# A change to a kernel

A Trainium2 kernel in raw Bass. Each change is traced through the code before it is run; then its result is given, and at the end why.

## The inputs

From the reference program:

~~~python
D_MODEL = 1024
BATCH = 1
SEQ = 1024
DEPTH = 1
PLE_DIM = 256
EPS = 1e-6
RG_WIDTH = 512
RG_BLOCKS = 8
RG_BLOCK_DIM = RG_WIDTH // RG_BLOCKS
RG_CONV = 4
RG_C = 8.0
FOX_HEADS = 8
FOX_HEAD_DIM = 64
FOX_WIDTH = FOX_HEADS * FOX_HEAD_DIM
FOX_QBLOCK = 128
FOX_F_BIAS = 3.0
ML_HEADS = 4
ML_HEAD_DIM = 128
ML_WIDTH = ML_HEADS * ML_HEAD_DIM
ML_CHUNK = 128
ML_F_BIAS = 3.0
MIX_WIDTH = RG_WIDTH + FOX_WIDTH + ML_WIDTH
IN_SIZES = (RG_WIDTH, RG_WIDTH,
            FOX_WIDTH, FOX_WIDTH, FOX_WIDTH, FOX_HEADS, FOX_WIDTH,
            ML_WIDTH, ML_WIDTH, ML_WIDTH, ML_HEADS, ML_HEADS, ML_WIDTH, ML_WIDTH)
IN_WIDTH = sum(IN_SIZES)
kernel_name = "hybrid_rglru_fox_mlstm_parallel_heads"
_drawn_inputs = setup_inputs
def setup_inputs(seed: int = 0) -> dict:
    key = jax.random.key(seed)
    ks = jax.random.split(key, 20)
    def nrm(k, shape, scale):
        return scale * jax.random.normal(k, shape, jnp.float32)
    u = jax.random.uniform(ks[10], (DEPTH, RG_WIDTH), jnp.float32, minval=0.9, maxval=0.999)
    a0 = u ** (1.0 / RG_C)
    rg_lambda = jnp.log(a0) - jnp.log1p(-a0)
    return {
        "x": nrm(ks[0], (BATCH, SEQ, D_MODEL), 1.0),
        "p": nrm(ks[1], (DEPTH, BATCH, SEQ, PLE_DIM), 1.0),
        "norm_g": 1.0 + nrm(ks[2], (DEPTH, D_MODEL), 0.02),
        "w_in": nrm(ks[3], (DEPTH, D_MODEL, IN_WIDTH), D_MODEL ** -0.5),
        "rg_conv_w": nrm(ks[4], (DEPTH, RG_CONV, RG_WIDTH), RG_CONV ** -0.5),
        "rg_conv_b": nrm(ks[5], (DEPTH, RG_WIDTH), 0.01),
        "rg_wa": nrm(ks[6], (DEPTH, RG_BLOCKS, RG_BLOCK_DIM, RG_BLOCK_DIM), RG_BLOCK_DIM ** -0.5),
        "rg_ba": nrm(ks[7], (DEPTH, RG_WIDTH), 0.01),
        "rg_wx": nrm(ks[8], (DEPTH, RG_BLOCKS, RG_BLOCK_DIM, RG_BLOCK_DIM), RG_BLOCK_DIM ** -0.5),
        "rg_bx": nrm(ks[9], (DEPTH, RG_WIDTH), 0.01),
        "rg_lambda": rg_lambda,
        "fox_b_f": FOX_F_BIAS + nrm(ks[11], (DEPTH, FOX_HEADS), 0.5),
        "fox_q_g": 1.0 + nrm(ks[12], (DEPTH, FOX_HEAD_DIM), 0.02),
        "fox_k_g": 1.0 + nrm(ks[13], (DEPTH, FOX_HEAD_DIM), 0.02),
        "ml_b_i": nrm(ks[14], (DEPTH, ML_HEADS), 0.5),
        "ml_b_f": ML_F_BIAS + nrm(ks[15], (DEPTH, ML_HEADS), 0.5),
        "w_out": nrm(ks[16], (DEPTH, MIX_WIDTH, D_MODEL), (MIX_WIDTH ** -0.5) * ((2 * DEPTH) ** -0.5)),
        "ple_norm_g": 1.0 + nrm(ks[17], (DEPTH, D_MODEL), 0.02),
        "w_ple_gate": nrm(ks[18], (DEPTH, D_MODEL, D_MODEL), D_MODEL ** -0.5),
        "w_ple": nrm(ks[19], (DEPTH, PLE_DIM, D_MODEL), 0.5 * PLE_DIM ** -0.5),
    }
def setup_inputs(seed=0):
    import zlib
    import numpy as np
    out = dict(_drawn_inputs(seed))
    spreads = {}
    factors = {'rg_conv_b': 4.632,
     'rg_ba': 64.0,
     'rg_bx': 64.0,
     'fox_b_f': 25.064,
     'fox_q_g': 8.0,
     'fox_k_g': 8.0,
     'ml_b_f': 21.477,
     'ple_norm_g': 64.0}
    for name, (base, spread) in spreads.items():
        noise = np.random.default_rng([zlib.crc32(name.encode()), seed]).standard_normal(out[name].shape)
        drawn = base * np.exp(spread * noise) if base else spread * noise
        out[name] = __import__('jax').numpy.asarray(drawn.astype(out[name].dtype))
    for name, factor in factors.items():
        out[name] = (out[name] * factor).astype(out[name].dtype)
    return out
~~~

## The kernel

This version passes the check below. Parts that the changes do not touch are left out, as marked.

~~~python
from contextlib import ExitStack
import concourse.bass as bass
from concourse import mybir
ALU = mybir.AluOpType
ACT = mybir.ActivationFunctionType
AX_X = mybir.AxisListType.X
F32 = mybir.dt.float32
FR = mybir.dt.float32r
P = 128
S = 1024
D = 1024
KD = D // P
HALF = 512
SB = S // P
PLE = 256
KP = PLE // P
EPS = 1e-6
KB = 1024
RG_W, FOX_W, ML_W = 512, 512, 512
FOX_H, FOX_D = 8, 64
ML_H = 4
CH = 128
NC = S // CH
CV = 130
RG_C = 8.0
NEG = -3.0e38
C_RX, C_RG = 0, 512
C_FQ, C_FK, C_FV, C_FF, C_FG = 1024, 1536, 2048, 2560, 2568
C_MQ, C_MK, C_MV, C_MI, C_MF, C_MO, C_MG = 3080, 3592, 4104, 4616, 4620, 4624, 5136
UNIT = {
# ... lines 31 to 35 left out
TURNS = 4
FIRST = {None: 0, "F": 1, "M": 1 + TURNS * len(UNIT["F"]), "R": 1 + TURNS * (len(UNIT["F"]) + len(UNIT["M"]))}
BLOCKS = FIRST["R"] + TURNS * len(UNIT["R"])
BEFORE_ML, BEFORE_RG, UNITS = TURNS, 2 * TURNS, 3 * TURNS
YB = (RG_W + FOX_W + ML_W) // P
SPLIT_ROWS = YB + KD + KP
FOX_ROW = RG_W // P
def spread(total, weights):
    return [total * sum(weights[:n + 1]) // sum(weights) for n in range(len(weights))]
FOX_LEAD = 24
FOX_WEIGHTS = [1, 1, 1, 1, 3, 3, 3, 3] * 2
FOX_EARLY = [1, 1, 2, 2]
PARAMS = 13
FA, FD = 13, 8
MA, MD = 16, 21
RA, RD = 17, 20
def ngroups(t):
    return sum(i % SB // 4 + 1 for i in range(t))
def uses(kind, turn, b):
    slot = UNIT[kind][b][1]
    n = 0
    for k in "FMR":
        mine = sum(1 for _, s in UNIT[k] if s == slot)
        if k == kind:
            return n + mine * turn + sum(1 for _, s in UNIT[k][:b + 1] if s == slot)
        n += mine * TURNS
def hybrid(nc, x, p, norm_g, w_in, conv_w, conv_b, wa, ba, wx, bx, lam, fox_b_f, q_g, k_g, ml_b_i, ml_b_f,
           w_out, ple_g, w_gate, w_ple, out):
    ctx = ExitStack()
    with ctx:
        BASE = 16512
        top = nc.sbuf_usable_end
        arena = ctx.enter_context(nc.sbuf_tensor("arena", [P, (top - BASE - 96) // 4], F32))
        def at(name, shape, dt, off):
            size = 4
            for n in shape[1:]:
                size *= n
            assert BASE + off + size <= top, (name, off, size)
            return nc.alloc_sbuf_tensor_at(name, shape, dt, offset=BASE + off)
        def sem(name):
            return ctx.enter_context(nc.semaphore(name))
        uh = at("uh", [P, KD, S], FR, 0)
        ul = at("ul", [P, KD, S], FR, 32 * KB)
        W0 = 64 * KB
# ... lines 80 to 82 left out
        Y = 100 * KB
        yt = at("yt", [P, 12, S], F32, Y)
        Y1, Y2, Y0 = Y, Y + 16 * KB, Y + 32 * KB
        C = Y + 48 * KB
# ... lines 87 to 91 left out
        prm = at("prm", [P, 96], F32, C + 2560)
# ... lines 93 to 95 left out
        SC = C + 4096
        zst = [at(f"zst{i}", [P, S], F32, SC + 4 * KB * i) for i in range(5)]
        S1 = SC + 20 * KB
        xt = at("xt", [P, SB, D], F32, Y)
        junk = at("junk", [P, 2, D], F32, S1 + 8 * KB)
        wgraw = at("wgraw", [P, KD, 16], F32, S1)
        wgh = at("wgh", [P, KD, 96], FR, S1 + 1 * KB)
        wgl = at("wgl", [P, KD, 96], FR, S1 + 4 * KB)
        xb = at("xb", [P, S], F32, Y1)
        ex = at("ex", [P, S], F32, Y1 + 4 * KB)
# ... lines 106 to 110 left out
        dl = at("dl", [P, S], F32, Y2 + 12 * KB)
        rm = at("rm", [P, S], F32, S1 + 24 * KB)
        crow = at("crow", [64, S], FR, S1 + 8 * KB)
        mc = at("mc", [P, NC], F32, S1 + 32 * KB)
        vhl = at("vhl", [P, SB, 2, P], FR, Y0)
        qb = [at(f"qb{i}", [P, S], FR, Y0 + (8 + 4 * i) * KB) for i in range(2)]
        pr = [at(f"pr{i}", [P, S], F32, Y2 + 4 * KB * i) for i in range(2)]
        og = at("og", [P, S], F32, Y2 + 8 * KB)
        ot = at("ot", [P, S], F32, Y2 + 12 * KB)
        qs = [at(f"qs{i}", [P, S], FR, S1 + 4 * KB * i) for i in range(2)]
        ka = [at(f"ka{i}", [P, S], FR, S1 + 4 * KB * (2 + i)) for i in range(2)]
        kb = [at(f"kb{i}", [P, S], FR, S1 + 4 * KB * (4 + i)) for i in range(2)]
        pt = at("pt", [P, SB, 2 * P], FR, S1 + 24 * KB)
        rq = [at(f"rq{i}", [P, S], F32, S1 + (24 + 4 * i) * KB) for i in range(2)]
        SM = S1 + 32 * KB
        oc = at("oc", [P, 2 * P], F32, SM + 64 + 1024)
        sm = at("sm", [P, 16], F32, SM + 64 + 2048)
        qth, qtl, kth, ktl = [at(n, [P, S], FR, S1 + 4 * KB * i) for i, n in enumerate(("qth", "qtl", "kth", "ktl"))]
        vhl2 = at("vhl2", [P, NC, 2 * CV], FR, S1 + 16 * KB)
        vh2, vl2 = vhl2[:, :, 0:CV], vhl2[:, :, CV:]
        eg = at("eg", [P, NC, CH], F32, S1 + 24 * KB + 256)
        hn = at("hn", [P, NC, CV], F32, S1 + 24 * KB + 256)
        kwh = at("kwh", [P, NC, P], FR, S1 + 28 * KB + 512)
        ucol = at("ucol", [P, NC, 4], F32, S1 + 35 * KB)
        dec = at("dec", [P, NC], F32, S1 + 35 * KB + 128)
        den = at("den", [P, NC], F32, S1 + 35 * KB + 192)
        kwl = at("kwl", [P, NC, P], FR, Y0)
        sch = at("sch", [P, S], FR, Y0 + 4 * KB)
# ... lines 139 to 142 left out
        ti2 = [at(f"ti{i}", [P, CV], F32, Y0 + 12 * KB + 544 * (5 + i)) for i in range(2)]
        xc, tr, ti, tt, l1, l2, tg = [at(n, [P, S], F32, S1 + 4 * KB * i) for i, n in
                                      enumerate(("xc", "tr", "ti", "tt", "l1", "l2", "tg"))]
        wad = at("wad", [P, 2, P], F32, S1 + 33 * KB)
        rcol = at("rcol", [P, 8], F32, S1 + 35 * KB + 256)
        wo = at("wo", [P, 12, 2, D], FR, 0)
        raw = zst[2:4]
        ysh = [at("ysh0", [P, HALF], FR, 96 * KB), at("ysh1", [P, HALF], FR, SC)]
        ysl = [at("ysl0", [P, HALF], FR, 98 * KB), at("ysl1", [P, HALF], FR, SC + 2 * KB)]
        ht = at("ht", [P, SB, D], F32, S1)
# ... lines 153 to 162 left out
        ps = [ctx.enter_context(nc.psum_tensor(f"ps{i}", [P, 2 * HALF], F32)) for i in range(4)]
# ... lines 164 to 166 left out
        c_dram = nc.dram_tensor("c_scratch", [FOX_H, 2, S], F32).ap()
        g_dram = nc.dram_tensor("g_scratch", [ML_H, S], F32).ap()
        wl_dram = nc.dram_tensor("wl_scratch", [ML_H, NC], F32).ap()
# ... lines 170 to 179 left out
        s_wh, s_ws = sem("w_hi_ready"), sem("w_split")
        s_z, s_ze = sem("z_half_done"), sem("z_half_saved")
        s_ga, s_gd, s_gm = sem("gate_act"), sem("gate_dve"), sem("gate_memsets")
# ... lines 183 to 186 left out
        s_fa, s_fd = sem("fox_prep_act"), sem("fox_prep_dve")
        s_ms, s_vt = sem("fox_meansq"), sem("fox_v_transposed")
        s_on, s_ck = sem("fox_ones_ready"), sem("fox_c_loaded")
        s_vh, s_vl = sem("fox_v_hi"), sem("fox_v_lo")
        s_og = sem("fox_gate_ready")
# ... lines 192 to 216 left out
        def blocks(kind, turn):
            n = len(UNIT[kind])
            return [(FIRST[kind] + n * turn + b, slot, c0 + P * turn) for b, (c0, slot) in enumerate(UNIT[kind])]
        @block.sync
        def _(sp):
            for i in range(SB):
                sp.dma_start(xt[:, i, :], x[0, i * P:(i + 1) * P, :]).then_inc(s_x[i], 16)
                if i == 3:
                    with nc.allow_non_contiguous_dma(reason="small parameter columns"):
                        sp.dma_start(prm[:, 0:8], norm_g.rearrange("l (k p) -> (l p) k", p=P)).then_inc(s_ng, 16)
            with nc.allow_non_contiguous_dma(reason="small parameter columns"):
                def col(c, n, src):
                    sp.dma_start(prm[:, c:c + n], src.rearrange("l (k p) -> (l p) k", p=P)).then_inc(s_par, 16)
                sp.dma_start(wgraw[:, :, 0:8], w_cols[:, :, C_FF:C_FF + 8]).then_inc(s_wgd, 16)
                sp.dma_start(wgraw[:, :, 8:16], w_cols[:, :, C_MI:C_MI + 8]).then_inc(s_wgd, 16)
# ... lines 232 to 242 left out
                for h in range(2):
                    sp.dma_start(prm[64 * h:64 * h + 64, 48:49], q_g.rearrange("l d -> d l")).then_inc(s_par, 16)
                    sp.dma_start(prm[64 * h:64 * h + 64, 49:50], k_g.rearrange("l d -> d l")).then_inc(s_par, 16)
            def load_blocks(kind, turn):
                for b, (B, slot, col) in enumerate(blocks(kind, turn)):
                    if not (isinstance(B, int) and B < 3):
                        sp.wait_ge(s_ws, B - 2)
                    sp.dma_start(wraw[slot][:, :, :], w_cols[:, :, bass.ds(col, P)]).then_inc(s_wd[slot], 16)
            def load_gates(r):
                if isinstance(r, int):
                    sp.wait_ge(s_rz, 1)
                else:
                    sp.wait_ge(s_rg, 4 * r)
                for gate, w in enumerate((wa, wx)):
                    for b in range(2):
                        sp.dma_start(wad[64 * b:64 * b + 64, gate, 64 * b:64 * b + 64],
                                     w[0, bass.ds(2 * r + b, 1), :, :].rearrange("o c d -> (o c) d")).then_inc(s_rw, 16)
# ... lines 260 to 267 left out
            def load_rows(src, n):
                for b in range(2):
                    if not isinstance(n, int) or n:
                        sp.wait_ge(s_ow, 2 * n + b - 1)
                    sp.dma_start(raw[b][:, :], src(b)).then_inc(s_od[b], 16)
# ... lines 273 to 287 left out
            with sp.Fori(0, SB) as i:
                sp.wait_ge(s_fin, i + 1)
                sp.dma_start(out[0, bass.ds(i * P, P), :], ht[:, bass.ds(i, 1), :].rearrange("p o d -> p (o d)"))\
                    .then_inc(s_out, 16)
            sp.wait_ge(s_out, 16 * SB)
        @block.gpsimd
        def _(g):
# ... lines 295 to 320 left out
            last.then_inc(s_wg, 1)
            def clear_rows():
                g.wait_ge(s_xT, 16)
                g.memset(rw[:, :], 0.0).then_inc(s_gm, 1)
                for h in range(2):
                    g.memset(qb[h][:, :].bitcast(F32), 0.0).then_inc(s_gm, 1)
                    g.memset(kb[h][:, :].bitcast(F32), 0.0).then_inc(s_gm, 1)
            def split(kind, turn):
                for b, (B, slot, _) in enumerate(blocks(kind, turn)):
                    g.wait_ge(s_wd[slot], 16 * uses(kind, turn, b))
                    if not (isinstance(B, int) and B < 3):
                        g.wait_ge(s_z, 2 * (B - 1))
                    g.tensor_tensor(tick[:, 2:3], tick[:, 0:1], tick[:, 1:2], ALU.add)
                    g.tensor_copy(wh[slot][:, :, :], wraw[slot][:, :, :]).then_inc(s_wh, 1)
                    g.wait_ge(s_wh, B)
                    g.tensor_tensor(wl[slot][:, :, :], wraw[slot][:, :, :], wh[slot][:, :, :],
                                    ALU.subtract).then_inc(s_ws, 1)
                    if isinstance(B, int) and B == 2:
                        clear_rows()
            for kind in "FMR":
                split(kind, 0)
                with g.Fori(1, TURNS) as turn:
                    split(kind, turn)
        @block.tensor
        def _(pe):
# ... lines 346 to 360 left out
            def run(steps, n):
                for _ in range(n):
                    if next(steps, 0) == 0:
                        break
# ... lines 365 to 385 left out
            run(first, 48)
            pe.wait_ge(s_ga, 10)
            for half in range(2):
                bank = (p_t, p_o)[half]
# ... lines 390 to 394 left out
            def fox(a, kind, turn):
# ... lines 396 to 401 left out
                for half in range(2):
                    bank = (p_t, p_o)[half]
                    for i in range(4):
                        last = nc.tensor.transpose(bank[:, i * P:(i + 1) * P],
                                                   zst[2][:, (4 * half + i) * P:][:, 0:P], ident[:, :])
                    last.then_inc(s_vt, 1)
                pe.wait_ge(s_hm, 3)
                for n in range(2):
                    pe.wait_ge(s_fa, FA * a + 1 + n)
                    for half in range(2):
                        cs = slice(half * HALF, (half + 1) * HALF)
                        last = mm(p_s[n][:, cs], headmean[:, :], pr[n][:, cs], start=True, stop=True)
                    last.then_inc(s_ms, 1)
                    run(steps, 3)
                run(steps, min(FOX_LEAD, total) - 12)
                def scores(t):
                    h, i = t // SB, t % SB
                    n = (i + 1) * P
                    if t == 0:
                        pe.wait_ge(s_on, 2)
                        pe.wait_ge(s_fa, FA * a + 13)
                        pe.wait_ge(s_fd, FD * a + 8)
                        pe.wait_ge(s_ck, 32 * (a + 1))
                    if t >= 2:
                        pe.wait_ge(s_ex, 16 * a + t - 1)
                    bank = p_s[t % 2]
                    for c0 in range(0, n, HALF):
                        c1 = min(c0 + HALF, n)
                        o = bank[:, c0:c1]
                        diag = c1 == n
                        mm(o, qs[h][:, i * P:(i + 1) * P], ka[h][:, c0:c1], start=True, stop=False)
                        if diag:
                            mm(bank[:, n - P:n], identr[:, :], maskr[:, :], start=False, stop=False)
                        last = mm(o, qb[h][:, i * P:(i + 1) * P], kb[h][:, c0:c1], start=False, stop=True)
                    last.then_inc(s_sc, 1)
# ... lines 437 to 439 left out
                for t in range(16):
                    h, i = t // SB, t % SB
                    groups = i // 4 + 1
                    todo, early = upto[t] - (upto[t - 1] if t else 0), 0
                    pe.wait_ge(s_pn, 16 * a + t + 1)
                    for g in range(groups):
                        n_g = 24 * a + 12 * h + max(0, i - 4) * 2 + min(i, 4) + g
                        if t == 0 and g == 0:
                            pe.wait_ge(s_vl, 2 * a + 2)
                        else:
# ... lines 450 to 535 left out
            def rglru(r, kind, turn):
                steps = z_steps(kind, turn)
                run(steps, 8)
                pe.wait_ge(s_unit, BEFORE_RG + r + 1)
                pe.wait_ge(s_rw, 64 * (r + 1))
                for half in range(2):
                    cs = slice(half * HALF, (half + 1) * HALF)
                    pe.wait_ge(s_rd, RD * r + 4 + 3 * half)
                    for gate in range(2):
                        mm(p_s[gate][:, cs], wad[:, gate, :], xc[:, cs], start=True, stop=True).then_inc(s_rg, 1)
                    run(steps, 3)
                run(steps, 100)
# ... lines 548 to 556 left out
            def row_block(grp, n, b):
# ... lines 558 to 561 left out
                for i in range(4):
                    if first and grp == 0:
                        if i == 0:
                            pe.wait_ge(s_ze, 2 * BLOCKS)
                        if i == 1:
                            pe.wait_ge(s_ra, RA * (TURNS - 1) + 7)
                    if first and grp == 1:
                        pe.wait_ge(s_h, i + 1)
# ... lines 570 to 588 left out
            def h_transposes(i):
                if i == 0:
                    pe.wait_ge(s_h, 6)
                    pe.wait_ge(s_pp, 16)
                else:
                    pe.wait_ge(s_ql, i)
                for k in range(KD):
                    nc.tensor.transpose(ps[1][:, k * P:(k + 1) * P], ht[:, i, k * P:(k + 1) * P], ident[:, :])
                for k in range(KP):
                    last = nc.tensor.transpose(ps[0][:, k * P:(k + 1) * P], praw[:, i, k * P:(k + 1) * P], ident[:, :])
                last.then_inc(s_qt, 1)
# ... lines 600 to 621 left out
        def _(act):
# ... lines 623 to 626 left out
            for i in range(SB):
# ... lines 628 to 632 left out
                act.wait_ge(s_ssq, i + 1)
                af(r, r, ACT.Ln, bias=prm[:, 52:53], scale=1.0 / D).then_inc(s_ln, 1)
                act.wait_ge(s_ln, i + 1)
                af(r, r, ACT.Exp, scale=-0.5).then_inc(s_rstd, 1)
# ... lines 637 to 645 left out
            act.wait_ge(s_id, 2)
            af(identr[:, :], ident[:, :], ACT.Copy).then_inc(s_cc, 1)
            af(maskr[:, :], maskf[:, :], ACT.Copy).then_inc(s_cc, 1)
            af(prm[:, 76:80], prm[:, 44:48], ACT.Abs).then_inc(s_lam0, 1)
            act.wait_ge(s_lam0, 1)
            af(prm[:, 56:60], prm[:, 76:80], ACT.Exp, scale=-1.0).then_inc(s_lam, 1)
            act.wait_ge(s_pc, 3)
            af(prm[:, 64:68], prm[:, 60:64], ACT.Ln).then_inc(s_lam, 1)
            act.wait_ge(s_gb, 48)
            act.wait_ge(s_xT, 16)
            for half in range(2):
                cs = slice(half * HALF, (half + 1) * HALF)
                act.wait_ge(s_z, half + 1)
                af(xb[0:96, cs], pz[half][0:96], ACT.Identity, bias=gcol[:, 0:1]).then_inc(s_ga, 1)
                af(ar[64:68, cs], pz[half][32:36], ACT.Copy).then_inc(s_ze, 1)
            act.wait_ge(s_ga, 2)
            af(ex[0:96, :], xb[0:96, :], ACT.Abs).then_inc(s_ga, 1)
            act.wait_ge(s_ga, 3)
            af(ex[0:96, :], ex[0:96, :], ACT.Exp, scale=-1.0).then_inc(s_ga, 1)
            act.wait_ge(s_ga, 4)
            af(ex[0:96, :], ex[0:96, :], ACT.Ln, bias=prm[0:96, 53:54]).then_inc(s_ga, 1)
            def save(kind, turn, upto, state, frees=None):
                while state[0] < upto // 8:
                    n = state[0]
                    b, half = n // 2, n % 2
                    B = FIRST[kind] + len(UNIT[kind]) * turn + b
                    act.wait_ge(s_z, 2 * B + half + 1)
                    if half == 0 and frees:
                        act.wait_ge(*frees[b])
                    af(zst[b][:, half * HALF:(half + 1) * HALF], pz[half], ACT.Copy).then_inc(s_ze, 1)
                    state[0] += 1
            st = [0]
            save("F", 0, 32, st)
            act.wait_ge(s_gm, 1)
            act.wait_ge(s_gd, 3)
            af(rw[0:4, :], ar[64:68, :], ACT.Copy).then_inc(s_ga, 1)
            act.wait_ge(s_gd, 2)
            af(crow[0:8, :], nb[0:8, :], ACT.Copy).then_inc(s_ga, 1)
            act.wait_ge(s_gd, 7)
            af(rw[64:68, :], ex[64:68, :], ACT.Exp).then_inc(s_ga, 1)
            act.wait_ge(s_gd, 8)
            af(rw[96:100, :], xb[64:68, :], ACT.Exp).then_inc(s_ga, 1)
            act.wait_ge(s_gd, 9)
            af(rw[32:36, :], lf[64:68, :], ACT.Exp).then_inc(s_ga, 1)
            act.wait_ge(s_ga, 8)
            with nc.allow_non_contiguous_dma(reason="last token of each chunk"):
                act.dma_start(g_dram, gr[64:68, :]).then_inc(s_gw, 16)
                act.dma_start(wl_dram, rw[64:68, :].rearrange("p (c t) -> p c t", t=CH)[:, :, CH - 1])\
                    .then_inc(s_gw, 16)
            for half in range(2):
                act.wait_ge(s_gt, half + 1)
                af(cols[:, 4 * half:4 * half + 4, :, :],
                   (p_t, p_o)[half].rearrange("p (c q r) -> p c q r", c=4, q=4)[:, :, :, 0:4], ACT.Copy)\
                    .then_inc(s_gc, 1)
            act.wait_ge(s_unit, 1)
            act.dma_start(c_dram[:, 0, :], crow[0:8, :].bitcast(F32)).then_inc(s_gw, 16)
            act.dma_start(c_dram[:, 1, :], crow[32:40, :].bitcast(F32)).then_inc(s_gw, 16)
            save("F", 0, 64, st)
            def fox(a, kind, turn):
                state = [0]
                total = 16 * len(UNIT[kind])
                frees = [(s_fd, FD * a + 1), (s_fd, FD * a + 2), (s_vt, 2 * a + 2), (s_og, a + 1), (s_ga, 1)]
                act.wait_ge(s_unit, a + 1)
                act.wait_ge(s_gc, 2)
                act.wait_ge(s_gw, 64)
                act.wait_ge(s_gm, 5)
                for h, row in enumerate((64, 0)):
                    act.dma_start(kb[h][row:row + 2, :].bitcast(F32), c_dram[bass.ds(2 * a + h, 1), :, :]
                                  .rearrange("o r s -> (o r) s")).then_inc(s_ck, 16)
                for n in range(2):
                    act.wait_ge(s_ze, 2 * (FIRST["F"] + 4 * a + n) + 2)
                    af(pr[n][:, :], zst[n][:, :], ACT.Square).then_inc(s_fa, 1)
                act.wait_ge(s_ze, 2 * (FIRST["F"] + 4 * a + 3) + 2)
                af(og[:, :], zst[3][:, :], ACT.Tanh, scale=0.5).then_inc(s_fa, 1)
                for half in range(2):
                    act.wait_ge(s_vt, 2 * a + half + 1)
                    src = (p_t, p_o)[half].rearrange("p (i h d) -> p i h d", i=4, h=2)
                    af(vhl[:, 4 * half:4 * half + 4, 0, 0:64], src[:, :, 0, :], ACT.Copy)
                    af(vhl[:, 4 * half:4 * half + 4, 1, 64:128], src[:, :, 1, :], ACT.Copy).then_inc(s_vh, 1)
                nc.scalar.preload_act_table_set("natural_log_exp_and_others")
                for n in range(2):
                    act.wait_ge(s_ms, 2 * a + n + 1)
                    af(rq[n][:, :], p_s[n][:, :], ACT.Ln, bias=prm[:, 52:53]).then_inc(s_fa, 1)
                for n in range(2):
                    act.wait_ge(s_fa, FA * a + 4 + n)
                    af(rq[n][:, :], rq[n][:, :], ACT.Exp, scale=-0.5).then_inc(s_fa, 1)
                act.wait_ge(s_fd, FD * a + 1)
                save(kind, turn, min(8, total), state, frees)
                af(qs[0][0:64, :], rq[0][0:64, :], ACT.Copy).then_inc(s_fa, 1)
                af(qs[1][64:128, :], rq[0][64:128, :], ACT.Copy).then_inc(s_fa, 1)
                act.wait_ge(s_fd, FD * a + 2)
                af(ka[0][0:64, :], rq[1][0:64, :], ACT.Copy).then_inc(s_fa, 1)
                save(kind, turn, min(16, total), state, frees)
                af(ka[1][64:128, :], rq[1][64:128, :], ACT.Copy).then_inc(s_fa, 1)
                af(ka[0][64:128, :], rq[1][0:64, :], ACT.Copy).then_inc(s_fa, 1)
                af(ka[1][0:64, :], rq[1][64:128, :], ACT.Copy).then_inc(s_fa, 1)
                save(kind, turn, min(FOX_LEAD, total), state, frees)
                done = min(FOX_LEAD, total)
                upto = spread(total - done, FOX_WEIGHTS)
                def probs(t):
                    h, i = t // SB, t % SB
                    n = (i + 1) * P
                    act.wait_ge(s_nm, 16 * a + t + 1)
                    if t >= 2:
                        act.wait_ge(s_pt, 24 * a + ngroups(t - 1))
                    af(pr[t % 2][:, 0:n], p_s[t % 2][:, 0:n], ACT.Exp, bias=sm[:, t % 2:t % 2 + 1],
                       accum_out=sm[:, 2 + t % 2:3 + t % 2]).then_inc(s_ex, 1)
                probs(0)
                for t in range(16):
                    h, i = t // SB, t % SB
                    for g in range(i // 4 + 1):
                        n_g = 24 * a + ngroups(t) + g
                        act.wait_ge(s_pt, n_g + 1)
                        if g == 0 and t:
                            act.wait_ge(s_pv, 16 * a + t)
                        j0, j1 = 4 * g, min(4 * g + 4, i + 1)
                        af(pt[:, j0:j1, 0:P], p_t[:, 0:(j1 - j0) * P].rearrange("p (j q) -> p j q", q=P), ACT.Copy)\
                            .then_inc(s_ph, 1)
                        if g == 0 and t < 15:
                            probs(t + 1)
                    act.wait_ge(s_pv, 16 * a + t + 1)
                    if t:
                        act.wait_ge(s_ot, 16 * a + t)
                    hi, lo = (slice(0, 64), slice(64, 128)) if h == 0 else (slice(64, 128), slice(0, 64))
                    af(oc[hi, :], p_o[lo, 0:2 * P], ACT.Copy).then_inc(s_oc, 1)
                    save(kind, turn, done + upto[t], state, frees)
            def mlstm(m, kind, turn):
                state = [0]
                total = 16 * len(UNIT[kind])
                done = min(24, total // 2)
                upto = spread(total - done, [1] * NC)
                frees = [(s_md, MD * m + 6), (s_md, MD * m + 11), (s_mvt, 2 * m + 2), (s_md, MD * m + 17),
                         (s_md, MD * m + 17)]
                B0 = FIRST["M"] + 5 * m
                act.wait_ge(s_unit, BEFORE_ML + m + 1)
                act.dma_start(eg[:, :, :].rearrange("p c t -> p (c t)"),
                              g_dram[bass.ds(m, 1), :].broadcast_to([P, S])).then_inc(s_mg, 16)
                act.dma_start(dec[:, :], wl_dram[bass.ds(m, 1), :].broadcast_to([P, NC])).then_inc(s_mg, 16)
                act.wait_ge(s_ze, 2 * B0 + 2)
                af(qth[:, :], zst[0][:, :], ACT.Copy).then_inc(s_ma, 1)
                act.wait_ge(s_md, MD * m + 1)
                af(kth[:, :], zst[1][:, :], ACT.Copy).then_inc(s_ma, 1)
                for half in range(2):
                    act.wait_ge(s_mvt, 2 * m + half + 1)
                    af(vh2[:, 4 * half:4 * half + 4, 0:P], (p_t, p_o)[half].rearrange("p (c e) -> p c e", e=P),
                       ACT.Copy).then_inc(s_ma, 1)
                save(kind, turn, min(8, total), state, frees)
                act.wait_ge(s_mg, 32 * (m + 1))
                act.wait_ge(s_md, MD * m + 2)
                for c in range(NC):
                    af(eg[:, c, :], eg[:, c, :], ACT.Exp, bias=ucol[:, c, 0:1], scale=-1.0).then_inc(s_ma, 1)
                save(kind, turn, min(16, total), state, frees)
                act.wait_ge(s_md, MD * m + 10)
                af(kwh[:, :, :].rearrange("p c d -> p (c d)"), zst[1][:, :], ACT.Copy).then_inc(s_ma, 1)
                act.wait_ge(s_md, MD * m + 14)
                af(sch[:, :], eg[:, :, :].rearrange("p c t -> p (c t)"), ACT.Copy).then_inc(s_ma, 1)
                act.wait_ge(s_ze, 2 * (B0 + 4) + 2)
                af(zst[3][:, :], zst[3][:, :], ACT.Tanh, scale=0.5).then_inc(s_ma, 1)
                af(yt[:, bass.ds(4 + m, 1), :].rearrange("p o s -> p (o s)"), zst[4][:, :], ACT.Tanh, scale=0.5)\
                    .then_inc(s_ma, 1)
                save(kind, turn, done, state, frees)
                for c in range(NC):
                    if c < NC - 1:
                        act.wait_ge(s_mc, (NC - 1) * m + c + 1)
                        if c > 0:
                            act.wait_ge(s_mi, NC * m + c)
                        af(chi[(c + 1) % 2][:, :], cf[:, :], ACT.Copy).then_inc(s_mch, 1)
                    act.wait_ge(s_mi, NC * m + c + 1)
                    if c > 1:
                        act.wait_ge(s_mh, NC * m + c - 1)
                    af(ti2[c % 2][:, :], (p_t, p_o)[c % 2][:, 0:CV], ACT.Identity, scale=ucol[:, c, 2:3])\
                        .then_inc(s_mt, 1)
                    save(kind, turn, done + upto[c], state, frees)
                save(kind, turn, total, state, frees)
            def loads(n, b):
                return 8 * (n - b) + 16
            def rows(grp, n, b, weights=None):
                first = isinstance(n, int) and n == 0
                if grp == 0:
                    if first:
                        act.wait_ge(s_z, 2 * BLOCKS)
                    if isinstance(n, int) and n == 1:
                        act.wait_ge(s_rd, RD * (TURNS - 1) + 7)
                    act.wait_ge(s_od[b], loads(n, b))
                    af(wo[:, bass.ds(n, 1), 0, :].rearrange("p o d -> p (o d)"), raw[b][:, :], ACT.Copy)\
# ... lines 831 to 835 left out
                af(ysh[b][:, :], yt[:, bass.ds(n, 1), grp * HALF:(grp + 1) * HALF].rearrange("p o s -> p (o s)"),
                   ACT.Copy).then_inc(s_yh, 1)
                if weights:
                    act.wait_ge(s_od[b], loads(n + 10, b))
# ... lines 840 to 843 left out
                    else:
                        af(to, raw[b][:, :], ACT.Copy).then_inc(s_oh, 1)
            def rglru(r, kind, turn):
                state = [0]
# ... lines 848 to 853 left out
                for half, cs in enumerate(halves):
                    act.wait_ge(s_ze, 2 * B0 + half + 1)
                    af(xc[:, cs], zst[0][:, cs], ACT.Identity, bias=rcol[:, 4:5], scale=rcol[:, 3:4]).then_inc(s_ra, 1)
                if kind is None:
                    rows(0, 0, 0)
                act.wait_ge(s_ze, 2 * B0 + 4)
                af(tg[:, :], zst[1][:, :], ACT.Tanh, scale=0.5).then_inc(s_ra, 1)
                save(kind, turn, min(8, total), state, frees)
                for half, cs in enumerate(halves):
# ... lines 863 to 876 left out
                for half, cs in enumerate(halves):
                    act.wait_ge(s_rd, RD * r + 13 + half)
                    af(l1[:, cs], tt[:, cs], ACT.Ln, scale=2.0).then_inc(s_ra, 1)
                    af(l2[:, cs], tt[:, cs], ACT.Ln, bias=prm[:, 53:54]).then_inc(s_ra, 1)
                save(kind, turn, min(24, total), state, frees)
                if kind is None:
# ... lines 883 to 909 left out
            def halves(i, b):
                act.wait_ge(s_qt, i + 1)
                if isinstance(i, int) and i == 0:
                    act.wait_ge(s_yl, 2 * YB)
                    act.wait_ge(s_yh, 2 * YB)
                if not (isinstance(i, int) and i < 2):
                    act.wait_ge(s_gp, 2 * (i - 1))
                af(hth[b][:, :, :].rearrange("p k s -> p (k s)"), ps[1][:, :], ACT.Copy)
                af(pth[b][:, :, :].rearrange("p k s -> p (k s)"), ps[0][:, 0:KP * P], ACT.Copy).then_inc(s_qh, 1)
            def stats(i, b):
                c = hr[:, b:b + 1]
                if not (isinstance(i, int) and i < 2):
                    act.wait_ge(s_th, i - 1)
                if not (isinstance(i, int) and i == 0):
                    act.wait_ge(s_q1, i)
                af(junk2[:, :], ht[:, bass.ds(i, 1), :].rearrange("p o d -> p (o d)"), ACT.Square, accum_out=c)\
                    .then_inc(s_q1, 1)
                act.wait_ge(s_q1, i + 1)
                af(c, c, ACT.Ln, bias=hr[:, 2:3], scale=4.0 / D).then_inc(s_q2, 1)
                act.wait_ge(s_q2, i + 1)
                af(c, c, ACT.Exp, scale=-0.5).then_inc(s_q3, 1)
            def gate(i, b):
                act.wait_ge(s_gp, 2 * i + 1)
                act.wait_ge(s_q3, i + 1)
                if not (isinstance(i, int) and i < 2):
                    act.wait_ge(s_fin, i - 1)
                af(th[b][:, :], ps[2][:, :], ACT.Tanh, scale=hr[:, b:b + 1]).then_inc(s_th, 1)
# ... lines 937 to 949 left out
        def _(dve):
# ... lines 951 to 956 left out
            for i in range(SB):
                dve.wait_ge(s_rstd, i + 1)
                v.tensor_scalar(xt[:, i, :], xt[:, i, :], prm[:, 80 + i:81 + i], None, ALU.mult).then_inc(s_xn, 1)
                if i == 4:
                    dve.wait_ge(s_ng, 16)
# ... lines 962 to 968 left out
            dve.wait_ge(s_par, PARAMS * 16)
            v.tensor_scalar(prm[:, 54:55], prm[:, 48:49], FOX_D ** -0.5, None, ALU.mult).then_inc(s_pc, 1)
            dve.wait_ge(s_ssq, 2)
            v.memset(rm[0:96, :], 1.0).then_inc(s_gv, 1)
# ... lines 973 to 977 left out
            def small(ins):
                pc[0] += 1
                ins.then_inc(s_pc, 1)
                dve.wait_ge(s_pc, 1 + pc[0])
# ... lines 982 to 995 left out
            small(v.tensor_scalar(prm[:, 44:48], t(2), RG_C / 2, None, ALU.mult))
            dve.wait_ge(s_ga, 5)
            v.scalar_tensor_tensor(lf[0:96, :], xb[0:96, :], 0.0, ex[0:96, :], ALU.min, ALU.subtract)\
                .then_inc(s_gd, 1)
# ... lines 1000 to 1016 left out
            dve.wait_ge(s_gd, 6)
            ch = lambda t: t[64:68, :].rearrange("p (c t) -> p c t", t=CH)
            v.tensor_tensor(ch(ex), bc(mc[64:68, :], CH), ch(gr), ALU.subtract).then_inc(s_gd, 1)
            v.tensor_tensor(ch(xb), ch(ar), bc(last_of(gr), CH), ALU.subtract).then_inc(s_gd, 1)
            v.tensor_tensor(lf[64:68, :], nb[64:68, :], gr[64:68, :], ALU.subtract).then_inc(s_gd, 1)
            dve.wait_ge(s_ga, 7)
            v.tensor_tensor(crow[32:40, :], nb[0:8, :], crow[0:8, :], ALU.subtract).then_inc(s_unit, 1)
            def fox(a):
                dve.wait_ge(s_unit, a + 1)
                for half in range(2):
                    dve.wait_ge(s_vh, 2 * a + half + 1)
                    src = (p_t, p_o)[half].rearrange("p (i h d) -> p i h d", i=4, h=2)
                    dst = vhl[:, 4 * half:4 * half + 4, :, :]
                    v.tensor_tensor(dst[:, :, 0, 64:128], src[:, :, 0, :], dst[:, :, 0, 0:64], ALU.subtract)
                    v.tensor_tensor(dst[:, :, 1, 0:64], src[:, :, 1, :], dst[:, :, 1, 64:128], ALU.subtract)\
                        .then_inc(s_vl, 1)
                dve.wait_ge(s_fa, FA * a + 3)
                v.scalar_tensor_tensor(og[:, :], og[:, :], 1.0, zst[3][:, :], ALU.add, ALU.mult).then_inc(s_og, 1)
                for n, g in ((0, 54), (1, 49)):
                    dve.wait_ge(s_fa, FA * a + 6 + n)
                    v.scalar_tensor_tensor(rq[n][:, :], zst[n][:, :], prm[:, g:g + 1], rq[n][:, :], ALU.mult, ALU.mult)\
                        .then_inc(s_fd, 1)
                dve.wait_ge(s_fd, FD * a + 2)
                head = (slice(0, 64), slice(64, 128))
                for h in range(2):
                    v.tensor_copy(qb[h][head[h], :], rq[0][head[h], :]).then_inc(s_fd, 1)
                for h in range(2):
                    dve.wait_ge(s_fa, FA * a + 8 + h)
                    v.tensor_tensor(qs[h][head[1 - h], :], rq[0][head[h], :], qs[h][head[h], :], ALU.subtract)\
                        .then_inc(s_fd, 1)
                for h in range(2):
                    dve.wait_ge(s_fa, FA * a + 10 + h)
                    v.tensor_tensor(kb[h][head[h], :], rq[1][head[h], :], ka[h][head[h], :], ALU.subtract)\
                        .then_inc(s_fd, 1)
                def maxima(t):
                    n = (t % SB + 1) * P
                    dve.wait_ge(s_sc, 16 * a + t + 1)
                    v.tensor_reduce(sm[:, 4 + t % 2:5 + t % 2], p_s[t % 2][:, 0:n], AX_X, ALU.max).then_inc(s_mx, 1)
                    dve.wait_ge(s_mx, 16 * a + t + 1)
                    v.tensor_scalar(sm[:, t % 2:t % 2 + 1], sm[:, 4 + t % 2:5 + t % 2], -1.0, None, ALU.mult)\
                        .then_inc(s_nm, 1)
                def scale(t):
                    n = (t % SB + 1) * P
                    dve.wait_ge(s_ex, 16 * a + t + 1)
                    v.reciprocal(sm[:, 6 + t % 2:7 + t % 2], sm[:, 2 + t % 2:3 + t % 2]).then_inc(s_rc, 1)
                    dve.wait_ge(s_rc, 16 * a + t + 1)
                    v.tensor_scalar(pr[t % 2][:, 0:n], pr[t % 2][:, 0:n], sm[:, 6 + t % 2:7 + t % 2], None, ALU.mult)\
                        .then_inc(s_pn, 1)
# ... lines 1065 to 1067 left out
                for t in range(16):
                    h, i = t // SB, t % SB
                    for g in range(i // 4 + 1):
                        n_g = 24 * a + ngroups(t) + g
                        dve.wait_ge(s_ph, n_g + 1)
                        j0, j1 = 4 * g, min(4 * g + 4, i + 1)
                        v.tensor_tensor(pt[:, j0:j1, P:], p_t[:, 0:(j1 - j0) * P].rearrange("p (j q) -> p j q", q=P),
                                        pt[:, j0:j1, 0:P], ALU.subtract).then_inc(s_pl, 1)
                        if g == 0 and i >= 4 and t + 2 < 16:
                            maxima(t + 2)
                    if t < 15:
                        scale(t + 1)
                    if i < 4:
                        maxima(t + 2)
                    hi = slice(0, 64) if h == 0 else slice(64, 128)
                    dve.wait_ge(s_oc, 16 * a + t + 1)
                    v.tensor_tensor(oc[hi, :], p_o[hi, 0:2 * P], oc[hi, :], ALU.add).then_inc(s_oa, 1)
                    dve.wait_ge(s_oa, 16 * a + t + 1)
                    v.tensor_tensor(ot[hi, i * P:(i + 1) * P], oc[hi, 0:P], oc[hi, P:], ALU.add).then_inc(s_ot, 1)
                dve.wait_ge(s_ot, 16 * a + 16)
                dve.wait_ge(s_og, a + 1)
                v.scalar_tensor_tensor(yt[:, bass.ds(a, 1), :].rearrange("p o s -> p (o s)"), ot[:, :], 0.5,
                                       og[:, :], ALU.mult, ALU.mult).then_inc(s_unit, 1)
            def mlstm(m):
                B0 = FIRST["M"] + 5 * m
                yrow = yt[:, bass.ds(4 + m, 1), :].rearrange("p o s -> p (o s)")
                e2 = eg[:, :, :].rearrange("p c t -> p (c t)")
                dve.wait_ge(s_unit, BEFORE_ML + m + 1)
                dve.wait_ge(s_ze, 2 * (B0 + 1) + 2)
                v.tensor_scalar(zst[1][:, :], zst[1][:, :], CH ** -0.5, None, ALU.mult).then_inc(s_md, 1)
                v.tensor_copy(ucol[:, :, :], cols[:, :, :, bass.ds(m, 1)].rearrange("p c q o -> p c (q o)"))\
                    .then_inc(s_md, 1)
# ... lines 1100 to 1102 left out
                dve.wait_ge(s_ma, MA * m + 1)
                v.tensor_tensor(qtl[:, :], zst[0][:, :], qth[:, :], ALU.subtract).then_inc(s_md, 1)
                dve.wait_ge(s_ma, MA * m + 2)
                v.tensor_tensor(ktl[:, :], zst[1][:, :], kth[:, :], ALU.subtract).then_inc(s_md, 1)
                for half in range(2):
                    dve.wait_ge(s_ma, MA * m + 3 + half)
# ... lines 1109 to 1111 left out
                dve.wait_ge(s_md, MD * m + 7)
                v.tensor_tensor(zst[1][:, :].rearrange("p (c d) -> p c d", d=P), p_s[1][:, :].rearrange(
                    "p (c d) -> p c d", d=P), bc(ucol[:, :, 3], P), ALU.mult).then_inc(s_md, 1)
                dve.wait_ge(s_ma, MA * m + 13)
# ... lines 1116 to 1126 left out
                dve.wait_ge(s_ma, MA * m + 16)
                v.scalar_tensor_tensor(zst[4][:, :], yrow, 1.0, zst[4][:, :], ALU.add, ALU.mult).then_inc(s_md, 1)
                dve.wait_ge(s_md, MD * m + 16)
                v.scalar_tensor_tensor(yrow, zst[3][:, :], 1.0, zst[4][:, :], ALU.add, ALU.mult).then_inc(s_md, 1)
                def outputs(c):
                    own, old = p_s[0][:, (c % 2) * HALF:][:, 0:2 * CV], (p_t, p_o)[c % 2][:, 0:2 * CV]
# ... lines 1133 to 1190 left out
            def ple_column(n, b):
                if not (isinstance(n, int) and n < 4):
                    dve.wait_ge(s_ow, n + 9)
                v.tensor_copy(pcol[:, b:b + 1], prm[:, 8:16][:, bass.ds(n - 2, 1)]).then_inc(s_pg, 1)
            def rglru(r, last=False):
                stt = v.scalar_tensor_tensor
# ... lines 1197 to 1210 left out
                dve.wait_ge(s_ra, RA * r + 3)
                stt(tg[:, :], tg[:, :], 1.0, zst[1][:, :], ALU.add, ALU.mult).then_inc(s_rd, 1)
                for half, cs in enumerate(halves):
                    dve.wait_ge(s_ra, RA * r + 4 + 2 * half)
# ... lines 1215 to 1254 left out
            def save_h(i):
                dve.wait_ge(s_hx, 16 * SB)
                if i % 4 < 3:
                    dve.wait_ge(s_ob, 3 * (i // 4) + i % 4 + 1)
                else:
                    dve.wait_ge(s_om, 12 * (i // 4 + 1))
                v.tensor_tensor(ht[:, i, :], ht[:, i, :], ps[i % 4][:, :], ALU.add).then_inc(s_h, 1)
# ... lines 1262 to 1284 left out
            def lows(i, b):
                dve.wait_ge(s_qh, i + 1)
                if not (isinstance(i, int) and i < 2):
                    dve.wait_ge(s_gp, 2 * (i - 1))
                v.tensor_tensor(htl[b][:, :, :].rearrange("p k s -> p (k s)"), ps[1][:, :],
                                hth[b][:, :, :].rearrange("p k s -> p (k s)"), ALU.subtract)
                v.tensor_tensor(ptl[b][:, :, :].rearrange("p k s -> p (k s)"), ps[0][:, 0:KP * P],
                                pth[b][:, :, :].rearrange("p k s -> p (k s)"), ALU.subtract).then_inc(s_ql, 1)
            def final(i, b):
                h = ht[:, bass.ds(i, 1), :].rearrange("p o d -> p (o d)")
                dve.wait_ge(s_th, i + 1)
                dve.wait_ge(s_gp, 2 * i + 2)
                v.scalar_tensor_tensor(th[b][:, :], th[b][:, :], 1.0, ps[3][:, :], ALU.add, ALU.mult).then_inc(s_t1, 1)
                dve.wait_ge(s_t1, i + 1)
                v.scalar_tensor_tensor(h, th[b][:, :], 0.5, h, ALU.mult, ALU.add).then_inc(s_fin, 1)
# ... lines 1300 to 1307 left out
def bc(ap, n):
    return ap.unsqueeze(2).broadcast_to([ap.shape[0], ap.shape[1], n])
_INS = ["x", "p", "norm_g", "w_in", "rg_conv_w", "rg_conv_b", "rg_wa", "rg_ba", "rg_wx", "rg_bx", "rg_lambda",
        "fox_b_f", "fox_q_g", "fox_k_g", "ml_b_i", "ml_b_f", "w_out", "ple_norm_g", "w_ple_gate", "w_ple"]
def kernel(**inputs):
# ... lines 1313 to 1317 left out
    for name in _INS:
        a = _np.ascontiguousarray(inputs[name])
        arrays[f"in_{name}"] = a
        args.append(nc.dram_tensor(f"in_{name}", a.shape, mybir.dt.from_np(a.dtype), kind="ExternalInput").ap())
    args.append(nc.dram_tensor("out_0", (1, S, D), F32, kind="ExternalOutput").ap())
# ... lines 1323 to 1326 left out
~~~

## The check

Each version is built for the chip and then run in the instruction-level simulator with its race detector on. The run must end, and the outputs must be finite and agree with the reference within bounds. A version can fail by a data race, a semaphore race, a deadlock, NaN or inf, wrong values, a read of memory that it has not written, or a refusal by the build. The simulator fills memory that was never written with NaN and refuses most reads of bytes that still belong to an earlier tile. The race detector takes semaphore waits and drains, with what follows from them, as order. Queue order serves between TensorE's matmuls and transposes, except in the row-tile case below; on another engine it does not order a compute instruction's write after an earlier compute instruction's read, whatever the distance. It also counts as data races, when nothing orders them, two engines on one PSUM bank and 32-partition quadrant, reads included; two matmuls from different row tiles of one tiling mode into one bank and quadrant; and two Pool instructions in which different Q7 cores both read or both write the same 16 partitions, the cores being counted from each operand's start partition. A wait on an engine's compute instruction covers its earlier compute instructions. Most reads of SBUF or PSUM bytes last written under another tensor's name are refused, padding included.

## Change 1, to the kernel above

~~~diff
--- before.py
+++ after.py
@@ -121,7 +121,7 @@
         ka = [at(f"ka{i}", [P, S], FR, S1 + 4 * KB * (2 + i)) for i in range(2)]
         kb = [at(f"kb{i}", [P, S], FR, S1 + 4 * KB * (4 + i)) for i in range(2)]
         pt = at("pt", [P, SB, 2 * P], FR, S1 + 24 * KB)
-        rq = [at(f"rq{i}", [P, S], F32, S1 + (24 + 4 * i) * KB) for i in range(2)]
+        rq = [at("rq0", [P, S], F32, SC + 16 * KB), at("rq1", [P, S], F32, W0 + 32 * KB)]
         SM = S1 + 32 * KB
         oc = at("oc", [P, 2 * P], F32, SM + 64 + 1024)
         sm = at("sm", [P, 16], F32, SM + 64 + 2048)
@@ -330,6 +330,8 @@
                     g.wait_ge(s_wd[slot], 16 * uses(kind, turn, b))
                     if not (isinstance(B, int) and B < 3):
                         g.wait_ge(s_z, 2 * (B - 1))
+                    if kind == "M" and isinstance(B, int) and b == 2:
+                        g.wait_ge(s_fd, FD * TURNS)
                     g.tensor_tensor(tick[:, 2:3], tick[:, 0:1], tick[:, 1:2], ALU.add)
                     g.tensor_copy(wh[slot][:, :, :], wraw[slot][:, :, :]).then_inc(s_wh, 1)
                     g.wait_ge(s_wh, B)
@@ -419,9 +421,12 @@
                     n = (i + 1) * P
                     if t == 0:
                         pe.wait_ge(s_on, 2)
+                        pe.wait_ge(s_fa, FA * a + 10)
+                        pe.wait_ge(s_fd, FD * a + 5)
+                        pe.wait_ge(s_ck, 32 * (a + 1))
+                    if t == SB:
                         pe.wait_ge(s_fa, FA * a + 13)
                         pe.wait_ge(s_fd, FD * a + 8)
-                        pe.wait_ge(s_ck, 32 * (a + 1))
                     if t >= 2:
                         pe.wait_ge(s_ex, 16 * a + t - 1)
                     bank = p_s[t % 2]
@@ -704,7 +709,7 @@
             def fox(a, kind, turn):
                 state = [0]
                 total = 16 * len(UNIT[kind])
-                frees = [(s_fd, FD * a + 1), (s_fd, FD * a + 2), (s_vt, 2 * a + 2), (s_og, a + 1), (s_ga, 1)]
+                frees = [(s_fd, FD * a + 1), (s_fd, FD * a + 3), (s_vt, 2 * a + 2), (s_og, a + 1), (s_fd, FD * a + 7)]
                 act.wait_ge(s_unit, a + 1)
                 act.wait_ge(s_gc, 2)
                 act.wait_ge(s_gw, 64)
@@ -726,19 +731,15 @@
                 for n in range(2):
                     act.wait_ge(s_ms, 2 * a + n + 1)
                     af(rq[n][:, :], p_s[n][:, :], ACT.Ln, bias=prm[:, 52:53]).then_inc(s_fa, 1)
-                for n in range(2):
-                    act.wait_ge(s_fa, FA * a + 4 + n)
+                    act.wait_ge(s_fa, FA * a + 4 + 2 * n)
                     af(rq[n][:, :], rq[n][:, :], ACT.Exp, scale=-0.5).then_inc(s_fa, 1)
                 act.wait_ge(s_fd, FD * a + 1)
                 save(kind, turn, min(8, total), state, frees)
                 af(qs[0][0:64, :], rq[0][0:64, :], ACT.Copy).then_inc(s_fa, 1)
-                af(qs[1][64:128, :], rq[0][64:128, :], ACT.Copy).then_inc(s_fa, 1)
-                act.wait_ge(s_fd, FD * a + 2)
+                act.wait_ge(s_fd, FD * a + 3)
                 af(ka[0][0:64, :], rq[1][0:64, :], ACT.Copy).then_inc(s_fa, 1)
                 save(kind, turn, min(16, total), state, frees)
-                af(ka[1][64:128, :], rq[1][64:128, :], ACT.Copy).then_inc(s_fa, 1)
                 af(ka[0][64:128, :], rq[1][0:64, :], ACT.Copy).then_inc(s_fa, 1)
-                af(ka[1][0:64, :], rq[1][64:128, :], ACT.Copy).then_inc(s_fa, 1)
                 save(kind, turn, min(FOX_LEAD, total), state, frees)
                 done = min(FOX_LEAD, total)
                 upto = spread(total - done, FOX_WEIGHTS)
@@ -750,6 +751,8 @@
                         act.wait_ge(s_pt, 24 * a + ngroups(t - 1))
                     af(pr[t % 2][:, 0:n], p_s[t % 2][:, 0:n], ACT.Exp, bias=sm[:, t % 2:t % 2 + 1],
                        accum_out=sm[:, 2 + t % 2:3 + t % 2]).then_inc(s_ex, 1)
+                head1 = [(qs[1][64:128, :], rq[0][64:128, :]), (ka[1][64:128, :], rq[1][64:128, :]),
+                         (ka[1][0:64, :], rq[1][64:128, :])]
                 probs(0)
                 for t in range(16):
                     h, i = t // SB, t % SB
@@ -768,6 +771,8 @@
                         act.wait_ge(s_ot, 16 * a + t)
                     hi, lo = (slice(0, 64), slice(64, 128)) if h == 0 else (slice(64, 128), slice(0, 64))
                     af(oc[hi, :], p_o[lo, 0:2 * P], ACT.Copy).then_inc(s_oc, 1)
+                    if t < 3:
+                        af(head1[t][0], head1[t][1], ACT.Copy).then_inc(s_fa, 1)
                     save(kind, turn, done + upto[t], state, frees)
             def mlstm(m, kind, turn):
                 state = [0]
@@ -1032,22 +1037,29 @@
                         .then_inc(s_vl, 1)
                 dve.wait_ge(s_fa, FA * a + 3)
                 v.scalar_tensor_tensor(og[:, :], og[:, :], 1.0, zst[3][:, :], ALU.add, ALU.mult).then_inc(s_og, 1)
-                for n, g in ((0, 54), (1, 49)):
-                    dve.wait_ge(s_fa, FA * a + 6 + n)
-                    v.scalar_tensor_tensor(rq[n][:, :], zst[n][:, :], prm[:, g:g + 1], rq[n][:, :], ALU.mult, ALU.mult)\
-                        .then_inc(s_fd, 1)
-                dve.wait_ge(s_fd, FD * a + 2)
+                q_scaled, k_scaled = [lambda n=n, g=g: v.scalar_tensor_tensor(
+                    rq[n][:, :], zst[n][:, :], prm[:, g:g + 1], rq[n][:, :], ALU.mult, ALU.mult)
+                    for n, g in ((0, 54), (1, 49))]
                 head = (slice(0, 64), slice(64, 128))
-                for h in range(2):
+                def q_again(h):
                     v.tensor_copy(qb[h][head[h], :], rq[0][head[h], :]).then_inc(s_fd, 1)
-                for h in range(2):
-                    dve.wait_ge(s_fa, FA * a + 8 + h)
+                def q_lo(h):
+                    dve.wait_ge(s_fa, FA * a + 8 + 3 * h)
                     v.tensor_tensor(qs[h][head[1 - h], :], rq[0][head[h], :], qs[h][head[h], :], ALU.subtract)\
                         .then_inc(s_fd, 1)
-                for h in range(2):
-                    dve.wait_ge(s_fa, FA * a + 10 + h)
+                def k_lo(h):
+                    dve.wait_ge(s_fa, FA * a + 9 + 3 * h)
                     v.tensor_tensor(kb[h][head[h], :], rq[1][head[h], :], ka[h][head[h], :], ALU.subtract)\
                         .then_inc(s_fd, 1)
+                dve.wait_ge(s_fa, FA * a + 5)
+                q_scaled().then_inc(s_fd, 1)
+                dve.wait_ge(s_fd, FD * a + 1)
+                q_again(0)
+                dve.wait_ge(s_fa, FA * a + 7)
+                k_scaled().then_inc(s_fd, 1)
+                q_lo(0)
+                dve.wait_ge(s_fd, FD * a + 3)
+                k_lo(0)
                 def maxima(t):
                     n = (t % SB + 1) * P
                     dve.wait_ge(s_sc, 16 * a + t + 1)
@@ -1084,6 +1096,8 @@
                     v.tensor_tensor(oc[hi, :], p_o[hi, 0:2 * P], oc[hi, :], ALU.add).then_inc(s_oa, 1)
                     dve.wait_ge(s_oa, 16 * a + t + 1)
                     v.tensor_tensor(ot[hi, i * P:(i + 1) * P], oc[hi, 0:P], oc[hi, P:], ALU.add).then_inc(s_ot, 1)
+                    if t < 3:
+                        (q_again, q_lo, k_lo)[t](1)
                 dve.wait_ge(s_ot, 16 * a + 16)
                 dve.wait_ge(s_og, a + 1)
                 v.scalar_tensor_tensor(yt[:, bass.ds(a, 1), :].rearrange("p o s -> p (o s)"), ot[:, :], 0.5,
~~~

### Trace

1. The hunks in order.
 - `rq`: rq0 moves to SC+16 KB, rq1 to W0+32 KB. Both were at S1+24 KB and S1+28 KB.
 - Pool `split`: a wait `s_fd >= FD*TURNS` for static M, b == 2.
 - PE `scores`: at t == 0 it waits for s_fa 10, s_fd 5 and s_ck; at t == 8 for s_fa 13 and s_fd 8.
 - ACT `frees`: entry 1 becomes s_fd 3, entry 4 becomes s_fd 7.
 - ACT: Ln and Exp are interleaved per n; the head 1 copies move out of the preparation.
 - ACT: the list `head1`, issued after the oc copy of t = 0, 1, 2.
 - DVE: q_scaled, q_again, k_scaled, q_lo, k_lo are reordered, and head 1's go to the ends of t = 0, 1, 2.

2. Space. rq0 covers SC+16 KB to SC+20 KB, exactly `zst[4]`. rq1 covers 64+32 = 96 KB to 100 KB, the last 4 KB before `Y = 100 * KB`. That is also `ysh0`/`ysl0` (96 KB, 98 KB), used only in the final rows. The region from W0 to Y is 36 KB. A weight buffer such as `wh[slot]` is [P, 8, 128] at 4 bytes, 4 KB, so nine fit: wraw, wh, wl for three slots. Their offsets (lines 80 to 82) and the slots in UNIT (lines 31 to 35) are left out. The added Pool wait sits at M's block b = 2, the place for a slot first used there, and the slot 2 buffers are the natural owners of 96 KB.

3. s_fa counts, ACT, per turn: Square 1, 2; Tanh 3; Ln0 4; Exp0 5; Ln1 6; Exp1 7; qs[0] 8; ka[0][0:64] 9; ka[0][64:128] 10; then qs[1] 11 at t=0, ka[1][64:128] 12 at t=1, ka[1][0:64] 13 at t=2. The total is 13 = FA. `act.wait_ge(s_fa, FA * a + 4 + 2 * n)` gives 4 and 6, the two Ln's. These close.

4. s_fd counts, DVE: q_scaled 1, q_again(0) 2, k_scaled 3, q_lo(0) 4, k_lo(0) 5, q_again(1) 6, q_lo(1) 7, k_lo(1) 8 = FD. The DVE waits for s_fa 5 before q_scaled (Exp0), 7 before k_scaled (Exp1), 8 and 11 in q_lo, 9 and 12 in k_lo. Each names the copy its own subtraction reads.

5. Do ACT and DVE wait in a circle? ACT needs s_fd 1 after Exp1, and q_scaled needs only s_fa 5. ACT needs s_fd 3 before ka[0], and k_scaled needs s_fa 7, already issued. q_lo(0) then needs s_fa 8, ahead of that ACT wait. At t=0 the DVE needs nothing from head 1; at t=1 it needs s_fa 11, issued by ACT at t=0; at t=2 it needs 12, issued at t=1. PE's scores(8) waits for 13 and 8, both produced by the end of t=2. No circle.

6. `zst[1]` reuse: `frees[1]` is s_fd 3, k_scaled, its last reader. That instruction follows the s_fa 7 wait, which covers the ACT Square. `zst[0]`: s_fd 1 follows the s_fa 5 wait, covering its Square. Both close.

7. rq0 against `zst[4]`. For F successors only zst[0..3] are saved. In fox(3) the successor is M, five blocks, and b = 4 waits for s_fd 8a+7 = 31, q_lo(1). That reads rq0 last on DVE and waited for s_fa 11, the ACT copy of rq0 into qs[1]. All readers are covered.

8. Head 1 buffers. scores(0..7) read qs[0], ka[0], qb[0], kb[0] only, so late writes to index 1 do not meet them. A new turn starts after s_unit a+1, which the DVE issues after all 16 tiles. The c rows in kb[1] are at partitions 0:2 while k_lo(1) writes 64:128. These close.

9. Can the Pool wait deadlock? M b=2 has B = 17+2 = 19. It waits for s_fd 32, the end of DVE's t=2 in fox(3). PE's z work there: 24 lead steps, then spread(56, FOX_WEIGHTS) gives 1, 3, 5, 7, 12. After t=3 that is 31 steps, while block 2 starts at step index 32. So PE wants block 2 only from t=4, by the printed weights; the step code itself is partly left out. No cycle is seen.

10. Does s_fd 32 cover every reader of rq1 before Pool overwrites those bytes? Readers in fox(3):
 - DVE k_scaled (in place), k_lo(0) and k_lo(1), the last being s_fd 32 itself.
 - ACT Exp1 in place, s_fa 46, and the ka[0] copies, s_fa 49 (3·13+10 for the second). Covered by later ACT progress.
 - ACT `(ka[1][64:128, :], rq[1][64:128, :])` at t=1, s_fa 51. k_lo(1) waits for FA*3+9+3 = 51. Covered.
 - ACT `(ka[1][0:64, :], rq[1][64:128, :])` at t=2, s_fa 52. k_lo(1) does not wait for 52.

11. Is the last one ordered another way? ACT's t=2 sequence is `af(oc[hi, :], ...).then_inc(s_oc, 1)` and then the third head1 copy. The DVE's t=2 waits for s_oc 16a+3, which covers the oc copy and what precedes it, not what follows. scale(3) waits for s_ex of probs(3), issued inside ACT's t=2 before oc; maxima(4) waits for PE. None lies after s_fa 52. So s_fd can reach 32 while the copy from rq1[64:128] is still pending.

12. Pool's remaining waits before the write: `s_wd[slot]` is a weight DMA, gated by s_ws; `s_z >= 2*(B-1) = 36` is M b=0's z (B = 17), finished in the lead; `s_wh >= 19` is Pool's own. The PE wait for s_fa 52 stands in scores(8), which comes after PE has left this part and gates none of these. Hence Pool's split at b=2 writes 96 to 100 KB with no order after ACT's read of rq1. The Trainium skill (architecture overview) says engines run independently unless a semaphore joins them.

13. Does the hidden layout matter? If slot 2's wl or wh lies at 96 KB, step 12 stands. If wraw[2] lies there, the sync DMA is not gated by s_fd at all, which is also unordered. If slot 2 first served M's b=4, Pool would wait for s_z 40, which needs 48 steps, reached about t=7, after scores(8) if that is issued two tiles ahead; the race would then close. The new wait at b == 2 speaks against that.

14. Weighing. The semaphore totals, the zst[4] alias and the reordering hold. The riskiest access is the overwrite of rq1, and its guard counts DVE's s_fd while the last reader is an ACT copy counted as s_fa 13. Values would probably come out right in time, but the detector requires order. The forecast is a data race between Pool's weight split and ACT's ka[1][0:64] copy in the last fox turn, with the hidden slot map as the remaining doubt.

Verdict before the run: it fails with a data race (chance of passing: 21 in 100).

### Result

The version failed with a data race.

~~~text
RaceCondition: Single-core race (core 0)
WRITE(wl2_59) without proper synchronization with prior op READ(rq1_106) which is Activation instruction #352, but this WRITE is only synchronized with Activation instructions through #351.
Prior Instruction I-4871 : ACT Activation out=[dt.float32r@ka1_101_set:[[1024, 64], [1, 1024]]] in=[dt.float32@rq1_106_set+65536:[[1024, 64], [1, 1024]], 0, 1, 0] func=ActivationFunctionType.Copy  update:S[fox_prep_act]++1
Current Instruction I-617 :  PL TensorTensor wait:S[w_hi_ready]>=19 out=[dt.float32r@wl2_59_set:[[1024, 128], [1, 1024]]] in=[dt.float32@wraw2_53_set:[[1024, 128], [1, 1024]], dt.float32r@wh2_56_set:[[1024, 128], [1, 1024]]] op=AluOpType.subtract  update:S[w_split]++1
~~~

## Trying a fix

Step 12 found this race. `wl2` is the memory of `rq1`; Pool's write behind `S[w_hi_ready]>=19` is M's `b == 2`, and Activation #352 is the `ka[1][0:64, :]` copy. The new guard `FD * TURNS` misses it; Pool also needs `s_fa` at `FA * TURNS`, 52.

~~~diff
--- before.py
+++ after.py
@@ -333,4 +333,5 @@
                     if kind == "M" and isinstance(B, int) and b == 2:
                         g.wait_ge(s_fd, FD * TURNS)
+                        g.wait_ge(s_fa, FA * TURNS)
                     g.tensor_tensor(tick[:, 2:3], tick[:, 0:1], tick[:, 1:2], ALU.add)
                     g.tensor_copy(wh[slot][:, :, :], wraw[slot][:, :, :]).then_inc(s_wh, 1)
~~~

The 52nd `s_fa` increment is the last `head1` copy itself, so the wait orders every Activation read of `rq1` before Pool's write, and `s_fd` still covers the DVE. The copy is issued at t = 2, while the tensor engine wants block 2 from t = 4 by the printed weights, so a deadlock is unlikely. No later increment of `s_fa` exists. The left-out slot map and step code could still hide a second fault. Chance of passing: 88 in 100.

The patched version passed the check.

The run confirms that the patched version is ordered at `rq1`; it was not run on a chip. The patch cures the fault, with a wait on the reading engine itself. Both waits are needed, since `s_fa` does not cover `k_lo(1)`. As it stands before the `wh` copy too, it gives up that copy's overlap with the last `head1` copy, though the message names only `wl2`. By the printed lines there is another place to mend, which was not run: `k_lo(1)` could wait for `FA * a + 13` in place of `FA * a + 12`, and Pool's `s_fd` wait would then cover the copy too.

## Why change 1 failed

The rule that decides is the check's: a write needs an order after each earlier read of the same bytes, and a count on one engine reaches another engine only as far as that engine itself waited. Before the change `rq[1]` lay at `S1 + 28 * KB`, away from this weight buffer. A chip is exposed too: the Trainium skill's architecture overview calls unsynchronised access by independent engines a real hazard.

The trace in hindsight. The forecast was right. Steps 10 and 11 decided it, and step 12 placed the write in Pool's split at b = 2 without settling which buffer is written. Steps 2 and 13 rested on the left-out slot map; the message settles that doubt, since the overwritten buffer is wl2, not wraw[2], and the block is not b = 4. Step 9 leaned on partly left-out step code; the patched version, which waits for one more count at the same place, shows that a guard there does not deadlock.

To carry over. When a buffer moves onto bytes that another engine later overwrites, list its readers on every engine and check that the new wait covers the last of each; a count on one engine covers another's only up to what that engine itself waited for.
